# A change to a kernel

A Trainium2 kernel in raw Bass. Each change is traced through the code before it is run; then its result is given, and at the end why.

## The inputs

From the reference program:

~~~python
D_MODEL = 1024
BATCH = 1
SEQ = 512
DEPTH = 2
CHUNK = 64
QBLOCK = 128
EPS = 1e-6
ADA_STD = 0.2
D_FF = 4 * D_MODEL
MIX_A = D_MODEL // 2
POOL_WINDOWS = (2, 4, 8, 16)
POOL_GROUPS = len(POOL_WINDOWS)
POOL_CH = MIX_A // POOL_GROUPS
MIX_B = D_MODEL - MIX_A
SSM_GROUP = 16
SSM_GROUPS = MIX_B // SSM_GROUP
SSM_STATE = 64
DT_MIN = 1e-3
DT_MAX = 1e-1
HEAD_DIM = 64
C_HEADS = (D_MODEL // 2) // HEAD_DIM
D_HEADS = (D_MODEL // 2) // HEAD_DIM
C_W = C_HEADS * HEAD_DIM
D_W = D_HEADS * HEAD_DIM
IDX_HEADS = 8
IDX_DIM = 64
IDX_SCALE = (IDX_HEADS ** -0.5) * (IDX_DIM ** -0.5)
TOPK_MAX = 256
IN_CD_WIDTHS = (C_W, C_W, C_W, IDX_HEADS * IDX_DIM, IDX_DIM, IDX_HEADS, D_W, D_W, D_W)
IN_CD = sum(IN_CD_WIDTHS)
N_EVEN = (DEPTH + 1) // 2
N_ODD = DEPTH // 2
kernel_name = "hybrid_pool_s5_dsa_stickbreak_trunk"
_drawn_inputs = setup_inputs
def setup_inputs(seed: int = 0) -> dict:
    key = jax.random.key(seed)
    ks = jax.random.split(key, 26)
    f32 = jnp.float32
    nrm = lambda k, shape, s: jax.random.normal(k, shape, f32) * s
    D = D_MODEL
    G, P, C = SSM_GROUPS, SSM_STATE, SSM_GROUP
    return {
        "x": nrm(ks[0], (BATCH, SEQ, D), 1.0),
        "c": nrm(ks[1], (BATCH, D), 1.0),
        "norm_g": 1.0 + nrm(ks[2], (DEPTH, 2, D), 0.1),
        "ada_w": nrm(ks[3], (DEPTH, 2, D, 3 * D), ADA_STD * D ** -0.5),
        "ada_b": nrm(ks[4], (DEPTH, 2, 3 * D), 0.01),
        "mlp_w1": nrm(ks[5], (DEPTH, D, D_FF), D ** -0.5),
        "mlp_w2": nrm(ks[6], (DEPTH, D_FF, D), D_FF ** -0.5),
        "ab_w_in": nrm(ks[7], (N_EVEN, D, MIX_A + MIX_B), D ** -0.5),
        "ab_w_out": nrm(ks[8], (N_EVEN, MIX_A + MIX_B, D), (MIX_A + MIX_B) ** -0.5),
        "pool_w": nrm(ks[9], (N_EVEN, POOL_GROUPS, POOL_CH, POOL_CH), POOL_CH ** -0.5),
        "pool_scale": 1.0 + nrm(ks[10], (N_EVEN, MIX_A), 0.1),
        "ssm_lam_re": -0.5 + nrm(ks[11], (N_EVEN, G, P), 0.01),
        "ssm_lam_im": jnp.pi * jnp.arange(P, dtype=f32) + nrm(ks[12], (N_EVEN, G, P), 0.01),
        "ssm_log_dt": jax.random.uniform(ks[13], (N_EVEN, G), f32, math.log(DT_MIN), math.log(DT_MAX)),
        "ssm_b_re": nrm(ks[14], (N_EVEN, G, P, C), (2 * C) ** -0.5),
        "ssm_b_im": nrm(ks[15], (N_EVEN, G, P, C), (2 * C) ** -0.5),
        "ssm_c_re": nrm(ks[16], (N_EVEN, G, C, P), (2 * P) ** -0.5),
        "ssm_c_im": nrm(ks[17], (N_EVEN, G, C, P), (2 * P) ** -0.5),
        "ssm_d": nrm(ks[18], (N_EVEN, MIX_B), 1.0),
        "glu_w": nrm(ks[19], (N_EVEN, MIX_B, MIX_B), MIX_B ** -0.5),
        "glu_b": nrm(ks[20], (N_EVEN, MIX_B), 0.01),
        "cd_w_in": nrm(ks[21], (N_ODD, D, IN_CD), D ** -0.5),
        "cd_w_out": nrm(ks[22], (N_ODD, C_W + D_W, D), (C_W + D_W) ** -0.5),
        "final_g": 1.0 + nrm(ks[23], (D,), 0.1),
    }
def setup_inputs(seed=0):
    import zlib
    import numpy as np
    out = dict(_drawn_inputs(seed))
    spreads = {}
    factors = {'ssm_lam_re': 64.0,
     'ssm_b_re': 3.076,
     'ssm_b_im': 3.373,
     'ssm_c_re': 3.248,
     'ssm_c_im': 3.056,
     'glu_b': 25.979}
    for name, (base, spread) in spreads.items():
        noise = np.random.default_rng([zlib.crc32(name.encode()), seed]).standard_normal(out[name].shape)
        drawn = base * np.exp(spread * noise) if base else spread * noise
        out[name] = __import__('jax').numpy.asarray(drawn.astype(out[name].dtype))
    for name, factor in factors.items():
        out[name] = (out[name] * factor).astype(out[name].dtype)
    return out
~~~

## The kernel

This version passes the check below. Parts that the changes do not touch are left out, as marked.

~~~python
import math
import concourse.bass as bass
from concourse import mybir
ALU = mybir.AluOpType
ACT = mybir.ActivationFunctionType
F32 = mybir.dt.float32
F32R = mybir.dt.float32r
I32 = mybir.dt.int32
AX_X = mybir.AxisListType.X
P = 128
D = 1024
L = 512
KC = D // P
NB = L // P
# ... lines 15 to 17 left out
QUARTERS = 4
QT = FF // QUARTERS // P
EPS = 1e-6
CHUNK = 64
HALF = D // 2
G, S, C = 32, 64, 16
# ... lines 24 to 34 left out
TAKEN = -3.0e38
FAR = 1.0e30
ADA_Q = 3 * D // 4
# ... lines 38 to 43 stand in the diff
    cursor = [(nc.sbuf_base + 63) // 64 * 64]
    def place(name, shape, dt=F32, offset=None):
        size = 4 * math.prod(shape[1:])
        if offset is None:
            offset = cursor[0]
            cursor[0] += (size + 31) // 32 * 32
        return nc.alloc_sbuf_tensor_at(name, shape, dt, offset=offset)
# ... lines 51 to 59 left out
    ada_ring = place("ada_ring", [P, ADA_RING, ADA_Q])
    ada_acc = place("ada_acc", [P, ADA_Q])
    ident = place("ident", [P, P])
    ones = place("ones", [P, P])
    pa = place("pa", [P, P])
    pb = place("pb", [P, 72])
# ... lines 66 to 73 left out
    sumsq_at = cursor[0]
    sumsq = place("sumsq", [P, L])
    sm = place("sm", [P, 32, GT], F32, offset=sumsq_at)
    rstd = place("rstd", [P, L])
    rms_col = small[:, 48:52]
    pool_w_t = place("pool_w_t", [P, 4, P])
    arena = cursor[0]
    assert arena - sumsq_at >= 4 * 10 * P
    def lay(at, name, shape, dt=F32):
        t = place(name, shape, dt, offset=at[0])
# ... lines 84 to 93 left out
    assert at[0] <= h_at + 2 * 4 * KC * L
# ... lines 95 to 103 left out
    assert at[0] <= ada_ring_at + 4 * ADA_RING * ADA_Q
    at = [arena]
    f_at = arena
# ... lines 107 to 114 left out
    ada_first = place("ada_first", [P, ADA_FIRST, D], F32, offset=g_at)
    assert g_at + 4 * ADA_FIRST * D <= at[0]
    raw_bn = place("raw_bn", [GT, 2, 2, S, C], F32, offset=f_at)
# ... lines 118 to 122 left out
    rot_c = lay(at, "rot_c", [P, GT, NRUN])
    rot_s = lay(at, "rot_s", [P, GT, NRUN])
    assert at[0] <= nc.sbuf_usable_end, (at[0], nc.sbuf_usable_end)
    ub = place("ub", [P, 4, RUN, NRUN], F32, offset=toep_at)
    at = [f_at]
# ... lines 128 to 133 stand in the diff
    y_run = place("y_run", [P, G, NRUN], F32, offset=toep_at)
    gate_t = place("gate_t", [P, 4, L], F32, offset=toep_at + 8192)
    c_nat = [place(f"c_nat{i}", [P, 4, 2, S], F32, offset=u_at + 12288 + 2048 * i) for i in range(2)]
    first_wide = [place(f"ada_first_w{i}", [P, 2, D], F32, offset=o)
                  for i, o in enumerate((w_at - 8192, w_at + 8192, w_at + 24576))]
    def first_home(e):
# ... lines 140 to 153 stand in the diff
        return ada_acc[:, g * (BAND + PAD) + BAND:(g + 1) * (BAND + PAD)]
    steps_off = work[3][:, 0:BAND]
    band_tmp = work[3][:, BAND:2 * BAND]
# ... lines 157 to 161 left out
    sq_x = place("sq_x", [P, D], F32, offset=e_at + 8192)
    f_tmp = place("f_tmp", [P, GT, RUN, C], F32, offset=e_at)
    f_tmp_b = place("f_tmp_b", [P, GT, RUN, C], F32, offset=e_at + 8192)
# ... lines 165 to 167 left out
    y_t = place("y_t", [P, 4, L], F32, offset=u_at)
    cat_f = place("cat_f", [P, 4, L], F32, offset=u_at + 8192)
    c_wide = place("c_wide", [P, KC, S], F32, offset=u_at)
# ... lines 171 to 173 left out
    assert at[0] <= u_at + 8192
# ... lines 175 to 179 left out
    ada_l1_ring = lay(at, "ada_l1_ring", [P, 16, ADA_Q])
    assert at[0] <= nc.sbuf_usable_end, (at[0], nc.sbuf_usable_end)
# ... lines 182 to 186 left out
    dsel = lay(at, "dsel", [P, sum((i + 1) * P for i in range(NB))])
# ... lines 188 to 195 left out
    W1 = sum((NB - j) * P for j in range(NB))
    z_at = [0, 4 * P, 7 * P, 9 * P]
    z_sb = [lay(at, f"z_sb{i}", [P, W1]) for i in range(2)]
    z_sb.append(place("z_sb2", [P, W1], F32, offset=sumsq_at))
    sp_sb = [lay(at, f"sp_sb{i}", [P, W1]) for i in range(2)]
    pT = lay(at, "pT", [P, NB, L])
    assert at[0] <= nc.sbuf_usable_end, (at[0], nc.sbuf_usable_end)
    p_at = [0, P, 3 * P, 6 * P]
    wi_row = place("wi_row", [P, L], F32, offset=ada_ring_at)
    probs_b = place("probs_b", [P, 10 * P], F32, offset=ada_ring_at)
# ... lines 206 to 211 left out
    y_out = place("y_out", [P, NB, D], F32, offset=arena)
    g_diag = place("g_diag", [P, KC, P], F32, offset=ada_ring_at + 4 * 10 * P)
    assert ada_ring_at + 4 * (10 + KC) * P <= ada_ring_at + 4 * ADA_RING * ADA_Q
    out_rms = small[:, 56:56 + NB]
    psum = nc.alloc_psum_tensor("psum", [P, 8 * L], F32)
    bank = [psum[:, i * L:(i + 1) * L] for i in range(8)]
    u_dram = nc.dram_tensor("u_scratch", (HALF, L), F32, kind="Internal").ap()
    y_dram = nc.dram_tensor("y_scratch", (HALF, L), F32, kind="Internal").ap()
    def sem(name):
        return nc.alloc_semaphore(name)
    def cols(w, c0, n=SLOT):
# ... lines 223 to 291 left out
    ada_in = [sem(f"ada_in{i}") for i in range(ADA_HOMES)]
    ada_in0 = [sem(f"ada_first_in{i}") for i in range(8)]
    ada_mid_in = [sem(f"ada_mid_in{i}") for i in range(8)]
    ada_used = sem("ada_used")
    ada_used_pe = sem("ada_used_pe")
    ada_sum = sem("ada_sum")
    mods_part = sem("mods_part")
# ... lines 299 to 337 left out
    v_ps = sem("v_ps")
    v_copied = sem("v_copied")
# ... lines 340 to 404 left out
    ADA_STEPS = 8 * 4
    ADA_EARLY = 8 * 2
    ADA_UNITS = {2: (0, 2 * D, HALF), 3: (0, 2 * D + HALF, HALF)}
# ... lines 408 to 419 left out
    def _(sp):
# ... lines 421 to 427 left out
        def load(n, src, q=None):
            if n >= 2:
                sp.wait_ge(lo_ready, n - 1 + (0 if q is None else 8 * q))
# ... lines 431 to 434 left out
        def load_first(e):
            part = D if e < 8 else 0
            if e >= ADA_FIRST + 6:
                sp.wait_ge(ada_used_pe, e - ADA_FIRST - 4)
            sp.dma_start(first_home(e), ada_w[0, 0, e % 8 * P:(e % 8 + 2) * P, part:part + D]
                         .rearrange("(r p) n -> p r n", p=P)).then_inc(ada_in0[e // 2], 16)
        ada_next = [16]
        def more_ada(count):
            for _ in range(count):
                n = ada_next[0]
                a, c0, w = ADA_UNITS[2 + n // 8]
                if n >= 16 + ADA_HOMES:
                    sp.wait_ge(ada_used, n - ADA_HOMES + 1)
                elif n == 16 + ADA_RING:
                    sp.wait_ge(y_ps, 4)
                sp.dma_start(ada_home(n), ada_w[0, a, n % 8 * P:(n % 8 + 1) * P, c0:c0 + w])\
                  .then_inc(ada_in[(n - 16) % ADA_HOMES], 16)
                ada_next[0] += 1
# ... lines 453 to 456 left out
        for e in range(8, ADA_EARLY, 2):
# ... lines 458 to 464 left out
        sp.dma_start(pool_w_t[:, :, :], pool_w[0].rearrange("g c d -> c g d")).then_inc(poolw_in, 16)
# ... lines 466 to 487 left out
        for j in range(8):
            a, c0, w = ADA_UNITS[2 + j // 4]
            sp.dma_start(ada_mid[:, 2 * j:2 * j + 2, :],
                         ada_w[0, a, j % 4 * 2 * P:(j % 4 + 1) * 2 * P, c0:c0 + w].rearrange("(r p) n -> p r n", p=P))\
# ... lines 492 to 500 left out
        more_ada(3)
        load(AB_OUT + 1, slots[AB_OUT + 1])
        more_ada(5)
# ... lines 504 to 522 stand in the diff
                sp.wait_ge(lo_ready, n - 1)
                sp.dma_start(raw[n % 2][:, :, 0:HD + 8], cols(cd_w_in[0], CD["ki"], HD + 8))\
                  .then_inc(raw_in[n % 2], 16)
            else:
                load(n, slots[n])
        with sp.Fori(0, QUARTERS) as q:
            quarter(1, q)
        for half in range(2):
            for b in range(NB):
                sp.wait_ge((fin_act, fin_dve)[b % 2], 2 * half + b // 2 + 1)
                sp.dma_start(out[0][b * P:(b + 1) * P, half * HALF:(half + 1) * HALF],
                             y_out[:, b, half * HALF:(half + 1) * HALF]).then_inc(out_done, 16)
        sp.wait_ge(out_done, 16 * 2 * NB)
    @block.gpsimd
    def _(pool):
        def own(ins):
            pool_n[0] += 1
            ins.then_inc(pool_own, 1)
        def settle():
            pool.wait_ge(pool_own, pool_n[0])
        own(pool.memset(ident[:, :], 0.0))
        own(pool.memset(ones[:, :], 1.0))
        settle()
        pool.affine_select(out=ident[:, :], in_=ident[:, :], compare_op=ALU.not_equal, fill=1.0,
# ... lines 547 to 561 left out
        def square_tile(k, wait):
# ... lines 563 to 565 left out
            if k == 0:
                ins = pool.tensor_tensor(sumsq[:, :], xT[:, k, :], xT[:, k, :], ALU.mult)
            else:
                own(pool.tensor_tensor(work[3][:, 0:L], xT[:, k, :], xT[:, k, :], ALU.mult))
                settle()
                ins = pool.tensor_tensor(sumsq[:, :], sumsq[:, :], work[3][:, 0:L], ALU.add)
            ins.then_inc(sumsq_ready, 1)
            squares[0] += 1
        for k in range(1, SQ):
            pool.wait_ge(square_in, k)
            pool.wait_ge(sumsq_ready, k)
            pool.tensor_tensor(sumsq[:, :], sumsq[:, :], work[1 + 2 * (k % 2)][:, 0:L], ALU.add)\
                .then_inc(sumsq_ready, 1)
        squares[0] = SQ
        def mlp(layer):
            t0 = first_tile[MLP[layer] + 8 * (QUARTERS - 1) + 4]
# ... lines 582 to 592 left out
        def keep_causal(buf, j, signal):
            v = buf[:, z_at[j]:z_at[j] + P]
            ins = pool.affine_select(out=v, in_=v, compare_op=ALU.is_gt, fill=0.0, base=0,
                                     pattern=[[1, P]], channel_multiplier=-1)
            ins.then_inc(signal, 1)
# ... lines 598 to 611 left out
    def _(act):
        def own(ins):
            act_n[0] += 1
            ins.then_inc(act_own, 1)
# ... lines 616 to 627 left out
        def prep(n, q=None):
# ... lines 629 to 635 left out
            act.activation(w_hi[n % 2][:, :, 0:w], raw[n % 2][:, :, 0:w], ACT.Copy).then_inc(hi_ready, 1)
        act.wait_ge(params, 1)
        act.activation(sm[:, 0, :], pb[:, 56:72], ACT.Exp).then_inc(setup_act, 1)
# ... lines 639 to 643 left out
        for k in range(KC):
            act.wait_ge(xT_ps, k + 1)
            act.activation(xT[:, k, :], bank[k % 4], ACT.Copy).then_inc(xT_out, 1)
# ... lines 647 to 651 left out
        def ada_rows_out(u):
            act.wait_ge(ada_used_pe, 8 * u + 8)
            own(act.activation(first_acc[u][:, 0:HALF], bank[4 - 2 * u], ACT.Copy))
            act.activation(first_acc[u][:, HALF:], bank[5 - 2 * u], ACT.Copy).then_inc(ada_row, 1)
            settle()
        def f_out(i):
            act.wait_ge(mats_ps, i + 1)
            dst = (e_re, e_im)[i // 4][:, (i % 4) * 4:(i % 4) * 4 + 4, :]
            act.activation(dst.rearrange("p t n -> p (t n)"), bank[F_BANK[i]], ACT.Copy).then_inc(mats_out, 1)
# ... lines 661 to 679 left out
        act.wait_ge(ada_used_pe, ADA_EARLY)
        prep(1)
        act.wait_ge(params_ps, 2)
        for ri in range(2):
            for g2 in range(2):
                part = slice(S * g2, S * g2 + S)
                own(act.activation(cb[ri][part, :, :],
                                   bank[4 + ri].rearrange("p (t g c) -> p g t c", g=2, c=C)[part, g2], ACT.Copy))
        settle()
        act.sem_inc(c_ready, 1)
        def copy_tile(t, dst, src=None, **kw):
            act.wait_ge(tile_done, t + 1)
            act.activation(dst, bank[t % 4] if src is None else src, ACT.Copy, **kw).then_inc(act_drain, 1)
# ... lines 693 to 717 left out
        for half in range(2):
            mag = sm[:, 5, half * GT // 2:(half + 1) * GT // 2].unsqueeze(2)
            d_ = decay(half).rearrange("p (t k) -> p t k", k=NRUN)
            own(act.activation(d_, mag.to_broadcast([P, GT // 2, NRUN]), ACT.Copy))
            settle()
            act.activation(d_[:, :, 0:1], mag, ACT.Copy, scale=0.0).then_inc(decay_ready, 1)
# ... lines 724 to 729 left out
        for r in range(2):
            copy_tile(first_tile[AB_IN + 2] + r, ua[:, r, :])
        prep(GLU)
        act.wait_ge(mats_ps, 9)
        for q in range(2):
            act.activation(kr[:, q::4, :], kr_part(q).rearrange("p (t n) -> p t n", n=P), ACT.Copy)\
# ... lines 736 to 744 left out
        for r in range(2):
            copy_tile(first_tile[AB_IN + 3] + r, ua[:, 2 + r, :])
        prep(AB_OUT)
        act.preload_act_table(ACT.Gelu_apprx_tanh)
        for half in range(2):
# ... lines 750 to 752 left out
                               bank[b].rearrange("p (g k) -> p g k", k=NRUN), ACT.Gelu_apprx_tanh)\
                   .then_inc(y_copied, 1)
            act.wait_ge(y_copied, 2 * half + 2)
# ... lines 756 to 764 stand in the diff
            act.activation(yg_hi[:, ct, :], y_t[:, ct, :], ACT.Copy).then_inc(gelu_hi, 1)
        act.preload_act_table(ACT.Sigmoid)
        act.wait_ge(ada_used, 16)
        for g in range(4):
            act.wait_ge(pool_ps, g + 1)
            act.activation(h_hi[:, g, :], bank[4 + g], ACT.Identity, scale=pb[:, 16 + g:17 + g])\
               .then_inc(cat_hi, 1)
        for m in range(4):
            t = first_tile[GLU] + m
            act.wait_ge(tile_done, t + 1)
            act.activation(gate_t[:, m, :], bank[t % 4], ACT.Sigmoid, bias=pb[:, 20 + m:21 + m])\
               .then_inc(act_drain, 1)
        for m in range(4):
            act.wait_ge(cat_mid, m + 1)
            act.activation(h_hi[:, 4 + m, :], cat_f[:, m, :], ACT.Copy).then_inc(cat_hi, 1)
        def square_out(k):
            act.wait_ge(dve_drain, drains[first_tile[AB_OUT] + k][1])
            if k == 0:
                act.activation(sumsq[:, :], xT[:, k, :], ACT.Square).then_inc(sumsq_ready, 1)
# ... lines 784 to 795 left out
        def quarter(layer, q, last=False):
            n0, t0 = MLP[layer], first_tile[MLP[layer]]
            a0 = 32 * layer
            for i in range(8):
                if not (last and i == 7):
                    prep(n0 + i + 1, q)
                if i < 4:
                    for r in range(2):
                        t = 2 * i + r
                        act.wait_ge(tile_done, t0 + t + 1 + 16 * q)
                        if t >= 2:
                            act.wait_ge(a_ready, a0 + t - 1 + 8 * q)
                        act.activation(work[t % 2][:, 0:L], bank[(t0 + t) % 4], ACT.Relu)\
                           .then_inc(act_drain, 1)
# ... lines 810 to 816 stand in the diff
        def index_relu(group):
            for cnt in group:
                i, h = INDEX[cnt]
# ... lines 820 to 824 left out
        def out_hi(pair):
            for tile, b, signal in ((pair, 7, oc_ps), (4 + pair, 6, o_ps)):
                act.wait_ge(signal, 2 * pair + 2)
                act.activation(h_hi[:, tile, :], bank[b], ACT.Copy).then_inc(cat_hi, 1)
        def z_copies(step, blocks):
# ... lines 830 to 832 left out
            for j in blocks:
                act.wait_ge(z_ps, NB * step + j + 1)
                act.activation(z[:, z_at[j]:z_at[j] + (NB - j) * P], score_bank(step, j)[:, 0:(NB - j) * P],
                               ACT.Copy).then_inc(z_copied, 1)
# ... lines 837 to 848 left out
        for j, (name, half) in enumerate(cd_slots):
# ... lines 850 to 854 left out
            if name == "ki":
                copy_tile(t0, ki_t[0:HD, :], bank[t0 % 4][0:HD, :])
                own(act.activation(ki_t[HD:, :], bank[t0 % 4][0:HD, :], ACT.Copy))
# ... lines 858 to 868 left out
            else:
                dst = qi_t if name == "qi" else qk[name]
                for r in range(2):
                    copy_tile(t0 + r, dst[:, 2 * half + r, :], scale=HD ** -0.5 if name in ("qd", "qc") else 1.0)
                    if n == index_first and r == 0:
                        act.wait_ge(wi_ps, 1)
                        act.activation(wi_t[:, :, :].rearrange("p b h -> p (b h)"), bank[7][:, 0:NB * 8],
                                       ACT.Copy).then_inc(wi_ready, 1)
                    index_relu(index_group(n, r))
        soft_logs(0)
        for step in range(1, H + 1):
            if step < H:
                z_copies(step, range(2 if step == 1 else NB))
            for n in range(NB):
# ... lines 883 to 886 left out
                act.activation(pT[:, 0:i + 1, i * P:(i + 1) * P],
                               bank[n % 2][:, 0:(i + 1) * P].rearrange("p (j q) -> p j q", q=P),
                               ACT.Copy).then_inc(t_copied, 1)
# ... lines 890 to 896 left out
            for j in range(NB):
                act.wait_ge(r_used, NB * (step - 1) + j + 1)
                v_ = z[:, z_at[j]:z_at[j] + (NB - j) * P]
                act.activation(v_, v_, ACT.Exp).then_inc(w_exp, 1)
# ... lines 901 to 923 left out
    def _(dve):
        def own(ins):
            dve_n[0] += 1
            ins.then_inc(dve_own, 1)
# ... lines 928 to 939 left out
        def ada_step():
# ... lines 941 to 944 left out
            if n < 16:
                dve.wait_ge(ada_mid_in[n // 2], 16)
                row = ada_mid[:, n, :]
            else:
                dve.wait_ge(ada_in[(n - 16) % ADA_HOMES], 16 * ((n - 16) // ADA_HOMES + 1))
                row = ada_home(n)
            if k == 0:
                ins = dve.tensor_scalar(acc[:, 0:w], row, pb[:, 0:1], None, ALU.mult)
            else:
                dve.wait_ge(ada_used, n)
                ins = dve.scalar_tensor_tensor(out=acc[:, 0:w], in0=row, scalar=pb[:, k:k + 1],
                                               in1=acc[:, 0:w], op0=ALU.mult, op1=ALU.add)
            ins.then_inc(ada_used, 1)
        def ada_steps(count):
            for _ in range(count):
                ada_step()
# ... lines 961 to 966 left out
        dve.tensor_copy(c_wide[:, :, 0:1], pb[:, 0:8].unsqueeze(2)).then_inc(c_wide_ready, 1)
# ... lines 968 to 985 left out
        M, A, SB = ALU.mult, ALU.add, ALU.subtract
# ... lines 987 to 1040 left out
        for m in (1, 2, 4):
# ... lines 1042 to 1050 left out
            tt(ni, t1[:, :, 0:m], t2[:, :, 0:m], A)
        ts(pw_ni[:, :, :], pw_im[:, :, :], -1.0, None, M)
        def token_rstd(a):
# ... lines 1054 to 1056 left out
            for b in range(NB):
                dve.tensor_scalar(rstd[:, b * P:(b + 1) * P], ident[:, :], rms_col[:, b:b + 1], None, M)\
                   .then_inc(norm_diag, 1)
        def first_scales():
            dve.wait_ge(ada_sum, 1)
            own(dve.tensor_tensor(mods[:, 0, 8:16], bank[7][:, 0:8], pa[:, 40:48], A))
            settle()
            dve.scalar_tensor_tensor(out=mods[:, 0, 8:16], in0=mods[:, 0, 8:16], scalar=1.0,
                                     in1=pa[:, 0:8], op0=A, op1=M).then_inc(first_scale, 1)
        def first_shifts():
            dve.wait_ge(ada_sum, 2)
            dve.tensor_tensor(mods[:, 0, 0:8], bank[7][:, 8:16], pa[:, 32:40], A).then_inc(mods_ready, 1)
            dve.wait_ge(mods_ready, 1)
            dve.wait_ge(first_scale, 1)
            dve.sem_inc(mods_part, 2)
        def ada_collect(u):
            a, c0, w = ADA_UNITS[u]
            c0, w = c0 // P, w // P
            dve.wait_ge(ada_sum, u + 1)
            dve.tensor_tensor(mods[:, a, c0:c0 + w], bank[7 - u % 2][:, 0:w],
                              pa[:, 32 + a * 24 + c0:32 + a * 24 + c0 + w], A).then_inc(mods_part, 1)
        def ada_scale(a, parts):
            dve.wait_ge(mods_part, parts)
            dve.scalar_tensor_tensor(out=mods[:, a, 8:16], in0=mods[:, a, 8:16], scalar=1.0,
                                     in1=pa[:, a * 8:a * 8 + 8], op0=A, op1=M).then_inc(mods_ready, 1)
            dve.wait_ge(mods_ready, a + 1)
        def ada_gate(a, parts):
            dve.wait_ge(mods_part, parts)
            own(dve.tensor_scalar(mods[:, a, 16:24], mods[:, a, 16:24], 1.0, None, A))
            settle()
# ... lines 1087 to 1096 left out
        tt(bz[1][:, :, :], bz[1][:, :, :], w3, A)
# ... lines 1098 to 1108 left out
        def prep(n, q=None):
            dve.wait_ge(hi_ready, n + 1 + (0 if q is None else 8 * q))
            w = HD + 8 if n == KI else SLOT
            dve.tensor_tensor(w_lo[n % 2][:, :, 0:w], raw[n % 2][:, :, 0:w],
                              w_hi[n % 2][:, :, 0:w].bitcast(F32), SB).then_inc(lo_ready, 1)
        prep(0)
# ... lines 1115 to 1124 stand in the diff
        def modulate(a):
            dve.wait_ge(rstd_ready, a + 1)
            scaled(a, 0)
            for k in range(KC):
# ... lines 1129 to 1131 left out
                dve.scalar_tensor_tensor(out=h_lo[:, k, :], in0=work[k % 4][:, 0:L], scalar=mods[:, a, k:k + 1],
                                         in1=h_hi[:, k, :].bitcast(F32), op0=A, op1=SB).then_inc(h_ready, 1)
# ... lines 1134 to 1136 left out
        for ri in range(2):
            for g2 in range(2):
                part = slice(S * g2, S * g2 + S)
                own(dve.tensor_copy(bd[ri][part, :, g2 * C:(g2 + 1) * C], bz[ri][part, :, :]))
# ... lines 1141 to 1146 left out
        ts(rot_c[:, :, :], rot_s[:, :, :], magic, None, A)
        ts(rot_c[:, :, :], rot_c[:, :, :], -magic, None, A)
# ... lines 1149 to 1158 left out
        for g_, p_first, p_second, op in ((g_re, pw_re, pw_ni, A), (g_ni, pw_ni, pw_re, SB)):
            tt(g_[:, :, :, :], by_channel(cb[0]), by_power(p_first), M)
            for n in (0, GT // 2):
                w = GT // 2
                tt(g_tmp[:, :, :, :], by_channel(cb[1], n, w), by_power(p_second, n, w), M)
                ins = dve.tensor_tensor(g_[:, n:n + w, :, :], g_[:, n:n + w, :, :], g_tmp[:, :, :, :], op)
                if g_ is g_ni and n:
                    ins.then_inc(g_ready, 1)
                else:
                    own(ins)
                    settle()
            if g_ is g_re:
                prep(3)
        dve.wait_ge(rot_sin, 1)
        ts(rot_c[:, :, :], rot_c[:, :, :], -2.0, 1.0, M, A)
        def chain(half):
# ... lines 1175 to 1187 left out
            tt(flat(s_re), flat(s_re), flat(s_t1), A)
            tt(flat(s_im), flat(s_im), flat(s_t2), SB)
            dve.wait_ge(decay_ready, half + 1)
            for s_ in (s_re, s_im):
                own(dve.tensor_tensor_scan(flat(s_), decay(half), flat(s_), 0.0, M, A))
# ... lines 1193 to 1198 left out
            dve.tensor_tensor(flat(s_t2), flat(s_re), flat(s_im), A).then_inc(states, 1)
# ... lines 1200 to 1207 left out
        ada_steps(8)
        prep(AB_OUT)
        ada_steps(4)
        for ct in range(4):
            gelu_low(ct)
        ada_steps(4)
        for g in range(4):
# ... lines 1215 to 1221 stand in the diff
                              gate_t[:, m, :].rearrange("p (j k) -> p j k", j=RUN),
                              y_t[:, m, :].rearrange("p (j k) -> p j k", j=RUN), M).then_inc(cat_mid, 1)
        for m in range(4):
# ... lines 1225 to 1227 left out
        ada_collect(2)
        ada_collect(3)
        ada_gate(0, 4)
        def residual(t, k, a, q=None):
            over = 0 if q is None else q
            dve.wait_ge(tile_done, t + 1 + 16 * over)
            dve.scalar_tensor_tensor(out=xT[:, k, :], in0=bank[t % 4], scalar=mods[:, a, 16 + k:17 + k],
                                     in1=xT[:, k, :], op0=M, op1=A).then_inc(dve_drain, 1)
# ... lines 1236 to 1260 stand in the diff
                        k = e % 8
                        dve.wait_ge(ada_l1[i], 32 * q + 32)
                        src = ada_l1_ring[:, e, :]
# ... lines 1264 to 1270 stand in the diff
                        ins.then_inc(ada_used, 1)
                for r in range(2):
                    t = 2 * i + r
                    if i < 4:
                        dve.wait_ge(act_drain, drains[t0 + t][1] + 8 * q)
                        if t >= 1:
                            dve.wait_ge(a_ready, a0 + t + 8 * q)
                        dve.tensor_tensor(work[2][:, 0:L], work[t % 2][:, 0:L], work[t % 2][:, 0:L], M)\
                           .then_inc(sq_ready, 1)
                        dve.wait_ge(sq_ready, a0 + t + 1 + 8 * q)
                        dve.wait_ge(square_done, a0 + t + 1 + 8 * q)
                        dve.tensor_tensor(a_lo[:, t, :], work[2][:, 0:L], a_hi[:, t, :].bitcast(F32), SB)\
# ... lines 1283 to 1294 stand in the diff
            ada_gate(a, 16)
        token_rstd(2)
        modulate(2)
# ... lines 1298 to 1300 left out
        def index_scores(group):
            for cnt in group:
# ... lines 1303 to 1307 left out
                if h == 0:
                    ins = dve.tensor_scalar(block_score(i), rel, w, None, M)
                else:
                    dve.wait_ge(idx_acc, cnt)
                    ins = dve.scalar_tensor_tensor(out=block_score(i), in0=rel, scalar=w,
                                                   in1=block_score(i), op0=M, op1=A)
                ins.then_inc(idx_acc, 1)
# ... lines 1315 to 1325 left out
        def selected_distances():
# ... lines 1327 to 1333 left out
            for i in range(1, NB):
# ... lines 1335 to 1337 left out
                tt(dsel[:, sel_at[i]:sel_at[i] + w], block_score(i), dist[:, off:off + w], A)
# ... lines 1339 to 1344 left out
        def softplus_sum(head):
            dve.wait_ge(z_soft, head + 1)
            dve.scalar_tensor_tensor(out=sp_sb[head % 2][:, :], in0=z_sb[head % 3][:, :], scalar=0.0,
                                     in1=sp_sb[head % 2][:, :], op0=ALU.max, op1=A).then_inc(sp_diag, 1)
        def score_rows(step):
            for n in range(NB):
# ... lines 1351 to 1355 left out
                dve.scalar_tensor_tensor(out=probs(step, i), in0=dsel[:, sel_at[i]:sel_at[i] + w],
                                         scalar=-SLOPES[step], in1=bank[4 + n % 2][:, 0:w],
                                         op0=M, op1=A).then_inc(s_used, 1)
# ... lines 1359 to 1390 left out
        for step in range(1, H + 1):
# ... lines 1392 to 1398 left out
            for j in range(NB):
                dve.wait_ge(r_ps, NB * (step - 1) + j + 1)
                v_ = zp[:, z_at[j]:z_at[j] + (NB - j) * P]
                dve.tensor_tensor(v_, v_, bank[j % 2][:, 0:(NB - j) * P], SB).then_inc(r_used, 1)
# ... lines 1403 to 1412 left out
        for k in range(KC):
            ins = dve.tensor_scalar(g_diag[:, k, :], ident[:, :], pb[:, 8 + k:9 + k], None, M)
            ins.then_inc(g_diag_ready, 1)
        with dve.Fori(0, QUARTERS - 1) as q:
            quarter(1, q)
        quarter(1, QUARTERS - 1, last=True)
# ... lines 1419 to 1421 left out
        for half in range(2):
            for b in range(1, NB, 2):
                dve.wait_ge(fin_ps, NB * half + b + 1)
                dve.tensor_scalar(y_out[:, b, half * HALF:(half + 1) * HALF], bank[NB * (1 - half) + b],
                                  out_rms[:, b:b + 1], None, M).then_inc(fin_dve, 1)
    @block.tensor
    def _(pe):
        def mm(o, lhsT, rhs, start, stop, **kw):
            return nc.tensor.matmul(o, lhsT, rhs, start=start, stop=stop, **kw)
        def transpose(o, in_):
            n = in_.shape[0]
            return nc.tensor.transpose(o, in_, ident[0:n, 0:n])
        def product(o, w, x_, first, last):
            (w_h, w_l), (x_h, x_l) = w, x_
            mm(o, w_h, x_h, first, False)
            mm(o, w_h, x_l, False, False)
            return mm(o, w_l, x_h, False, last)
# ... lines 1439 to 1452 left out
        def ada_pair(e):
            pe.wait_ge(ada_in0[e // 2], 16)
            for turn in range(2):
                for r in range(2):
                    part = (turn + r) % 2
                    last = mm(bank[4 - 2 * (e // 8) + part][S * r:S * r + S, :], c_wide[:, (e + r) % 8, :],
                              first_home(e)[:, r, part * HALF:(part + 1) * HALF],
                              e % 8 == 0, e % 8 == 6, skip_group_check=True)
                    if turn:
                        last.then_inc(ada_used_pe, 1)
        def ada_columns(u):
# ... lines 1464 to 1466 left out
            for j in range(KC):
                last = mm(bank[7][:, u * 8 + j:u * 8 + j + 1], first_acc[u][:, j * P:(j + 1) * P], ones[:, 0:1],
# ... lines 1469 to 1471 left out
        for k in range(KC):
            if k >= 4:
                pe.wait_ge(xT_out, k - 3)
# ... lines 1475 to 1491 stand in the diff
                    last_ = mm(bank[5][:, b:b + 1], squares[:, b * P:(b + 1) * P], ones[:, 0:1],
                               first and b == 0, not first and b == NB - 1, skip_group_check=True)
                return last_
            pe.wait_ge(sumsq_ready, SQ * a)
            token_sums(sumsq, True)
            pe.wait_ge(last_square, a)
            token_sums(work[2], False).then_inc(norm_sum, 1)
            idle_products(3)
            spread(a)
            idle_products(9)
        def spread(a):
            for b in range(NB):
                pe.wait_ge(norm_diag, NB * a + b + 1)
                last_ = mm(bank[6][:, b * P:(b + 1) * P], ones[:, :], rstd[:, b * P:(b + 1) * P],
                           b == 0, b == NB - 1, skip_group_check=True)
# ... lines 1507 to 1523 left out
        for e in range(10, ADA_EARLY, 2):
# ... lines 1525 to 1536 left out
        def slot_ready(n, q=None):
            pe.wait_ge(lo_ready, n + 1 + (0 if q is None else 8 * q))
        def tile_free(t, q=None):
            if t >= 4:
                by_dve, count = drains[t - 4]
                pe.wait_ge(dve_drain if by_dve else act_drain, count + (0 if q is None else 8 * q))
        def weight(n, k, c0, w=P):
            return w_hi[n % 2][:, k, c0:c0 + w], w_lo[n % 2][:, k, c0:c0 + w]
        def h(k, c0=0, w=L):
            return h_hi[:, k, c0:c0 + w], h_lo[:, k, c0:c0 + w]
# ... lines 1547 to 1551 left out
        def first_tiles(n, t, ready, value, q=None, moving=h):
            for r in range(2):
                tile_free(t + r, q)
            for k in range(8):
                pe.wait_ge(ready, value(k))
# ... lines 1557 to 1560 left out
        def plain_slots(n0, count, ready, base):
            for n in range(n0, n0 + count):
# ... lines 1563 to 1568 left out
        def injections():
            pe.wait_ge(u_in, 16 * RUN)
            pe.wait_ge(mats_out, 8)
            for g in range(G):
                t, p0 = g // 2, S * (g % 2)
                for e_, b0 in ((e_re, 4), (e_im, 6)):
                    o = bank[b0 + t // 8][p0:p0 + S, (t % 8) * NRUN:(t % 8 + 1) * NRUN]
                    last = mm(o, e_[:, t, p0:p0 + S], u_run[:, g, :], True, True)
# ... lines 1577 to 1579 left out
        pe.wait_ge(mods_part, 2)
# ... lines 1581 to 1598 left out
        for t4 in range(GT // 4):
            for b_, g_ in ((bd[0], g_re), (bd[1], g_ni)):
                for q in range(4):
                    t = 4 * t4 + q
                    mm(kr_part(q)[:, t4 * P:(t4 + 1) * P], b_[:, t, :],
                       g_[:, t, 0:RUN, :].rearrange("p m c -> p (m c)"), t4 == 0 and g_ is g_re, False,
                       skip_group_check=True)
        for q in range(4):
            last = mm(kr_part(q).rearrange("p (t n) -> p t n", n=P)[:, :, 0:C],
                      ident[0:2 * C, 0:2 * C], skip_d[:, q::4, :], False, True, skip_group_check=True)
        last.then_inc(mats_ps, 1)
# ... lines 1610 to 1615 stand in the diff
            return bank[2 * (t // 8) + g % 2][:, (t % 8) * NRUN:(t % 8 + 1) * NRUN]
        def toep_outputs(half):
            for g in range(half * GT, (half + 1) * GT):
                mm(y_at(g), toep[:, g, :], u_run[:, g, :], g % GT < 2, False, skip_group_check=True)
        def state_outputs(t):
            for g_, b_ in ((g_re, s_t1), (g_ni, s_t2)):
                for g2 in range(2):
                    part = slice(S * g2, S * g2 + S)
                    last_ = mm(y_at(2 * t + g2)[:, 1:], g_[part, t, 1:, :].rearrange("p m c -> p (m c)"),
                               b_[part, t, 0:NRUN - 1], False, t % 8 == 7 and g_ is g_ni, skip_group_check=True)
                    if t % 8 == 7 and g_ is g_ni:
# ... lines 1627 to 1631 left out
                state_outputs(t)
        half_outputs(0)
        pe.wait_ge(act_drain, drains[first_tile[GLU] - 1][1])
# ... lines 1635 to 1648 stand in the diff
            mm(o[:, PAD:BAND], v_tok[:, 0, d_cols], band(g)[:, PAD:], False, False, skip_group_check=True)
            for b in range(1, NB):
                w = min(BAND, L - b * P)
                last = mm(o[:, b * P:b * P + w], v_tok[:, b, d_cols], band(g)[:, 0:w], False, b == NB - 1,
                          skip_group_check=True)
# ... lines 1654 to 1670 left out
        ada_sums(8 * 3, 2)
        ada_sums(8 * 4, 3)
        for i in range(4):
            n = AB_OUT + i
# ... lines 1675 to 1690 stand in the diff
                slot_ready(n0 + i, q)
                t, moving = t0 + 2 * i, h if i < 4 else a
                if i == 0:
                    first_tiles(n0, t, h_ready, lambda k: 8 * (2 * layer + 1) + k + 1, q)
                elif i == 4:
                    first_tiles(n0 + 4, t, a_ready, lambda k: a0 + k + 1 + 8 * q, q, a)
# ... lines 1697 to 1705 stand in the diff
            for cnt in group:
                i, hh = INDEX[cnt]
                if cnt == 3:
# ... lines 1709 to 1712 left out
                mm(bank[4 + cnt % 4][:, 0:(i + 1) * P], qi_t[p0:p0 + HD, hh // 2, i * P:(i + 1) * P],
# ... lines 1714 to 1719 left out
        def scores(step, n):
# ... lines 1721 to 1727 left out
            mm(bank[4 + n % 2][:, 0:(i + 1) * P], qc[p0:p0 + HD, t, i * P:(i + 1) * P],
               kc[p0:p0 + HD, t, 0:(i + 1) * P], True, True).then_inc(s_ps, 1)
            mm(score_bank(step, n)[:, 0:(NB - j) * P], kd[p1:p1 + HD, t, j * P:(j + 1) * P],
# ... lines 1731 to 1742 left out
        def stick_sums(pr):
            s_ = sp_sb[pr % 2]
            pe.wait_ge(sp_ready, NB * (pr + 1))
            for j in range(NB):
# ... lines 1747 to 1752 left out
                last = mm(o[:, 0:w], tri[:, :], s_[:, z_at[j]:z_at[j] + w], True, j == NB - 1)
                for j2 in range(j + 1, NB):
                    w2 = (NB - j2) * P
                    last = mm(o[:, w - w2:w], ones[:, :], s_[:, z_at[j2]:z_at[j2] + w2], False,
                              j2 == NB - 1)
                last.then_inc(r_ps, 1)
        def outputs(pr):
# ... lines 1760 to 1765 left out
            for j in range(NB):
                last_c = mm(bank[7][po:po + HD, j * P:], vc[:, j, pr * HD:(pr + 1) * HD],
# ... lines 1768 to 1771 left out
                last_d = mm(bank[6][ps_:ps_ + HD, j * P:], vd[:, j, hs * HD:(hs + 1) * HD],
# ... lines 1773 to 1898 left out
~~~

## The check

Each version is built for the chip and then run in the instruction-level simulator with its race detector on. The run must end, and the outputs must be finite and agree with the reference within bounds. A version can fail by a data race, a semaphore race, a deadlock, NaN or inf, wrong values, a read of memory that it has not written, or a refusal by the build. The simulator fills memory that was never written with NaN and refuses most reads of bytes that still belong to an earlier tile.

## Change 1, to the kernel above

~~~diff
--- before.py
+++ after.py
@@ -38,6 +38,7 @@
 ADA_RING = 3
 ADA_FIRST = 8
 ADA_HOMES = 8
+WARM = 10
 def trunk(nc, x, c, norm_g, ada_w, ada_b, mlp_w1, mlp_w2, ab_w_in, ab_w_out, pool_w, pool_scale,
           ssm_lam_re, ssm_lam_im, ssm_log_dt, ssm_b_re, ssm_b_im, ssm_c_re, ssm_c_im, ssm_d,
           glu_w, glu_b, cd_w_in, cd_w_out, final_g, out):
@@ -128,6 +129,7 @@
     ua = lay(at, "ua", [P, 4, L])
     v_tok = place("v_tok", [P, NB, HALF], F32, offset=f_at)
     g_tmp = place("g_tmp", [P, GT // 2, RUN + 1, C], F32, offset=toep_at + 8192)
+    ada_acc_c = place("ada_acc_c", [P, ADA_Q], F32, offset=sumsq_at)
     ada_acc_b = place("ada_acc_b", [P, ADA_Q], F32, offset=at[0])
     kr = lay(at, "kr", [2 * C, GT, P])
     assert at[0] <= g_at
@@ -140,14 +142,19 @@
         if ADA_FIRST <= e < ADA_FIRST + 6:
             return first_wide[(e - ADA_FIRST) // 2][:, :, :]
         return ada_first[:, e % (ADA_FIRST + 6):e % (ADA_FIRST + 6) + 2, :]
+    LATE_FROM = 40
+    LATE_STEPS = {1: range(0, 2), 2: range(2, 5), 3: range(5, 8)}
+    late_done = [43, 44, 47, 48, 49, 52, 53, 54]
     ada_mid = place("ada_mid", [P, 16, HALF], F32, offset=h_at)
     ada_more = place("ada_more", [P, ADA_HOMES - ADA_RING, ADA_Q], F32, offset=g_at)
     assert g_at + 4 * (ADA_HOMES - ADA_RING) * ADA_Q <= toep_at
     def ada_home(n):
+        if n >= LATE_FROM:
+            return ada_ring[:, (n - LATE_FROM) % ADA_RING, :]
         at_ = (n - 16) % ADA_HOMES
         return ada_ring[:, at_, :] if at_ < ADA_RING else ada_more[:, at_ - ADA_RING, :]
     def ada_sum_home(u):
-        return {2: sumsq, 3: rstd}.get(u, ada_acc if u % 2 else ada_acc_b)
+        return {2: sumsq, 3: rstd, 7: ada_acc_c}.get(u, ada_acc if u % 2 else ada_acc_b)
     def band(g):
         return ada_acc[:, g * (BAND + PAD):g * (BAND + PAD) + BAND]
     def first_band(g):
@@ -504,19 +511,32 @@
         load(AB_OUT + 2, slots[AB_OUT + 2])
         more_ada(8)
         load(AB_OUT + 3, slots[AB_OUT + 3])
-        more_ada(16)
-        assert ada_next[0] == 2 * ADA_STEPS - ADA_EARLY
+        more_ada(8)
+        assert ada_next[0] == LATE_FROM
         sp.wait_ge(cat_ready, 8)
-        def quarter(layer, q):
+        def late_row(j):
+            a, c0, w = ADA_UNITS[7]
+            if j < ADA_RING:
+                sp.wait_ge(ada_used, LATE_FROM - ADA_HOMES + j + 1)
+            else:
+                sp.wait_ge(ada_used, late_done[j - ADA_RING])
+            sp.dma_start(ada_home(LATE_FROM + j), ada_w[0, a, j * P:(j + 1) * P, c0:c0 + w])\
+              .then_inc(ada_in[j % ADA_RING], 16)
+        def quarter(layer, q, first=False):
             n0 = MLP[layer]
             for i in range(8):
                 load(n0 + i, w1_src(layer, q, i) if i < 4 else w2_src(layer, q, i - 4), q)
                 if layer == 0:
                     for e in (2 * i, 2 * i + 1):
-                        sp.wait_ge(ada_used, 2 * ADA_STEPS - ADA_EARLY - 16 + e + 1 + 16 * q)
+                        if not first:
+                            sp.wait_ge(ada_used, 2 * ADA_STEPS - ADA_EARLY - 16 + e + 1 + 16 * q)
                         sp.dma_start(ada_l1_ring[:, e, :], ada_src(2 + e // 8, q, e % 8))\
                           .then_inc(ada_l1[i], 16)
-        with sp.Fori(0, QUARTERS) as q:
+                if first:
+                    for j in {0: range(0, 3), 2: range(3, 5), 3: range(5, 8)}.get(i, ()):
+                        late_row(j)
+        quarter(0, 0, first=True)
+        with sp.Fori(1, QUARTERS) as q:
             quarter(0, q)
         for n in range(CD_IN, MLP[1]):
             if n == KI:
@@ -756,9 +776,10 @@
             for i in range(0, RUN, 2):
                 act.dma_start(y_rows(half, i), y_run[i * C:(i + 1) * C, half * GT:(half + 1) * GT, :])\
                    .then_inc(y_out_s[half], 16)
-        for b in range(NB):
-            act.wait_ge(v_ps, NB)
-            act.activation(v_tok[:, b, :], bank[4 + b], ACT.Copy).then_inc(v_copied, 1)
+        for g in range(4):
+            act.wait_ge(v_ps, g + 1)
+            act.activation(v_tok[:, :, g * P:(g + 1) * P], bank[4 + g].rearrange("p (b d) -> p b d", d=P), ACT.Copy)\
+               .then_inc(v_copied, 1)
         act.wait_ge(states, 2)
         for ct in range(4):
             act.wait_ge(y_in[ct // 2], 16 * 2)
@@ -810,7 +831,8 @@
                         act.wait_ge(act_drain, drains[t0 + t][1] + 8 * q)
                         act.activation(a_hi[:, t, :], work[t % 2][:, 0:L], ACT.Square)\
                            .then_inc(square_done, 1)
-        with act.Fori(0, QUARTERS) as q:
+        quarter(0, 0)
+        with act.Fori(1, QUARTERS) as q:
             quarter(0, q)
         token_rms(2, first_tile[CD_IN] - 1)
         modulate(2)
@@ -1115,10 +1137,10 @@
         tt(f_im[:, :, :, :], fb(bz[1]), fp(pw_re), M)
         tt(f_tmp_b[:, :, :, :], fb(bz[0]), fp(pw_im), M)
         dve.tensor_tensor(f_im[:, :, :, :], f_im[:, :, :, :], f_tmp_b[:, :, :, :], A).then_inc(f_ready, 1)
+        first_scales()
         for g in range(1, 4):
             make_band(g)
         dve.sem_inc(bands, 1)
-        first_scales()
         def scaled(a, k):
             dve.scalar_tensor_tensor(out=work[k % 4][:, 0:L], in0=xT[:, k, :], scalar=mods[:, a, 8 + k:9 + k],
                                      in1=bank[6], op0=M, op1=M).then_inc(xn_ready, 1)
@@ -1215,7 +1237,7 @@
             dve.wait_ge(cat_hi, g + 1)
             dve.scalar_tensor_tensor(out=h_lo[:, g, :], in0=bank[4 + g], scalar=pb[:, 16 + g:17 + g],
                                      in1=h_hi[:, g, :].bitcast(F32), op0=M, op1=SB).then_inc(cat_ready, 1)
-        ada_steps(4)
+        ada_steps(3)
         for m in range(4):
             dve.wait_ge(act_drain, drains[first_tile[GLU] + m][1])
             dve.tensor_tensor(cat_f[:, m, :].rearrange("p (k j) -> p j k", j=RUN),
@@ -1236,25 +1258,35 @@
         for i in range(4):
             n = AB_OUT + i
             prep(n + 1)
-            ada_steps((6, 4, 4, 3)[i])
+            ada_steps((5, 3, 3, 2)[i])
             for r in range(2):
                 residual(first_tile[n] + r, 2 * i + r, 0)
-                if r == 0:
-                    ada_collect(4 + i)
-                    if i == 2:
+                if r == 0 and i:
+                    ada_collect(3 + i)
+                    if i == 3:
                         ada_scale(1, 7)
-                    if i == 3:
-                        ada_gate(1, 8)
                 if r == 0 and i < 3:
-                    ada_steps((3, 4, 4)[i])
+                    ada_steps((2, 3, 3)[i])
         token_rstd(1)
         modulate(1)
-        def quarter(layer, q, last=False):
+        def quarter(layer, q, last=False, first=False):
             n0, t0 = MLP[layer], first_tile[MLP[layer]]
             a0 = 32 * layer
             for i in range(8):
                 if not (last and i == 7):
                     prep(n0 + i + 1, q)
+                if first:
+                    for j in LATE_STEPS.get(i, ()):
+                        dve.wait_ge(ada_in[j % ADA_RING], 16 * (3 + j // ADA_RING + 1))
+                        row = ada_home(LATE_FROM + j)
+                        if j == 0:
+                            ins = dve.tensor_scalar(ada_acc_c[:, :], row, pb[:, 0:1], None, M)
+                        else:
+                            dve.wait_ge(ada_used, late_done[j] - 1)
+                            ins = dve.scalar_tensor_tensor(out=ada_acc_c[:, :], in0=row, scalar=pb[:, j:j + 1],
+                                                           in1=ada_acc_c[:, :], op0=M, op1=A)
+                        ins.then_inc(ada_used, 1)
+                        dve.wait_ge(ada_used, late_done[j])
                 if layer == 0:
                     for r in range(2):
                         e = 2 * i + r
@@ -1264,7 +1296,8 @@
                         if k == 0:
                             ins = dve.tensor_scalar(ada_acc[:, :], src, pb[:, 0:1], None, M)
                         else:
-                            dve.wait_ge(ada_used, 2 * ADA_STEPS - ADA_EARLY + e + 16 * q)
+                            late = sum(len(v_) for i_, v_ in LATE_STEPS.items() if i_ <= i) if first else 8
+                            dve.wait_ge(ada_used, LATE_FROM + late + e + 16 * q)
                             ins = dve.scalar_tensor_tensor(out=ada_acc[:, :], in0=src,
                                                            scalar=pb[:, k:k + 1], in1=ada_acc[:, :],
                                                            op0=M, op1=A)
@@ -1283,12 +1316,16 @@
                            .then_inc(a_ready, 1)
                     else:
                         residual(t0 + t, t - 8, 2 * layer + 1, q)
+                if first and i == 3:
+                    ada_collect(7)
+                    ada_gate(1, 8)
                 if layer == 0 and i % 4 == 3:
                     s = i // 4
                     dve.wait_ge(ada_sum, 8 + s + 1 + 2 * q)
                     dve.tensor_tensor(mods[:, 2 + s, bass.ds(q * 6, 6)], bank[7][:, 0:6],
                                       pa[:, bass.ds(q * 6 + 32 + (2 + s) * 24, 6)], A).then_inc(mods_part, 1)
-        with dve.Fori(0, QUARTERS) as q:
+        quarter(0, 0, first=True)
+        with dve.Fori(1, QUARTERS) as q:
             quarter(0, q)
         for a in (2, 3):
             ada_scale(a, 16)
@@ -1475,17 +1512,17 @@
             for b in range(NB):
                 last = transpose(bank[k % 4][:, b * P:(b + 1) * P], x_nat[:, b, k * P:(k + 1) * P])
             last.then_inc(xT_ps, 1)
-        def ada_sums(value, unit, q=None):
-            pe.wait_ge(mods_part, unit if q is not None else max(2, unit - 1))
+        def ada_sums(value, unit, q=None, part=None):
+            pe.wait_ge(mods_part, part if part is not None else unit if q is not None else max(2, unit - 1))
             pe.wait_ge(ada_used, value - ADA_EARLY)
             acc = ada_acc if q is not None else ada_sum_home(unit)
             o = bank[7] if q is not None else bank[7 - unit % 2]
             for j in range(6 if q is not None else ADA_UNITS[unit][2] // P):
                 last = mm(o[:, j:j + 1], acc[:, j * P:(j + 1) * P], ones[:, 0:1], True, True)
             last.then_inc(ada_sum, 1)
-        def idle_products(count):
+        def idle_products(count, o=bank[4]):
             for _ in range(count):
-                mm(bank[4][:, 0:P], ident[:, :], ident[:, :], True, True)
+                mm(o[:, 0:P], ident[:, :], ident[:, :], True, True)
         def norm(a):
             def token_sums(squares, first):
                 for b in range(NB):
@@ -1610,6 +1647,7 @@
         slot_ready(AB_IN + 3)
         for r in range(2):
             tile(AB_IN + 3, first_tile[AB_IN + 3] + r, r)
+        idle_products(WARM, bank[1])
         pe.wait_ge(toep_in, 16 * 2 * RUN)
         def y_at(g):
             t = g // 2
@@ -1635,14 +1673,14 @@
         half_outputs(1)
         pe.wait_ge(inj_read, 2)
         pe.wait_ge(poolw_in, 16)
-        for b in range(NB):
-            for g in range(4):
-                last = mm(bank[4 + b][:, g * P:(g + 1) * P], ua[:, g, b * P:(b + 1) * P], pool_w_t[:, g, :],
-                          g == 0, g == 3, skip_group_check=True)
+        for g in range(4):
+            for b in range(NB):
+                last = mm(bank[4 + g][:, b * P:(b + 1) * P], ua[:, g, b * P:(b + 1) * P], pool_w_t[:, g, :],
+                          b == 0, b == NB - 1, skip_group_check=True)
             last.then_inc(v_ps, 1)
         pe.wait_ge(bands, 1)
-        pe.wait_ge(v_copied, NB)
         for g in range(4):
+            pe.wait_ge(v_copied, g + 1)
             d_cols = slice(g * P, (g + 1) * P)
             o = bank[4 + g]
             mm(o[:, 0:PAD], v_tok[:, 0, d_cols], first_band(g), True, False, skip_group_check=True)
@@ -1675,16 +1713,15 @@
             slot_ready(n)
             if i == 0:
                 first_tiles(n, first_tile[n], cat_ready, lambda k: k + 1)
-                ada_sums(8 * 5, 4)
             else:
                 for r in range(2):
                     tile(n, first_tile[n] + r, r)
                     if r == 0:
-                        ada_sums(8 * (5 + i), 4 + i)
+                        ada_sums(8 * (4 + i), 3 + i)
         norm(1)
         def a(k):
             return a_hi[:, k, :], a_lo[:, k, :]
-        def quarter(layer, q):
+        def quarter(layer, q, first=False):
             n0, t0 = MLP[layer], first_tile[MLP[layer]]
             a0 = 32 * layer
             for i in range(8):
@@ -1697,9 +1734,13 @@
                 else:
                     for r in range(2):
                         tile(n0 + i, t + r, r, q, moving)
+                if first and i == 3:
+                    ada_sums(ADA_EARLY + late_done[7], 7)
                 if layer == 0 and i % 4 == 3:
-                    ada_sums(2 * ADA_STEPS + 8 * (i // 4 + 1) + 16 * q, 8 + i // 4 + 2 * q, q)
-        with pe.Fori(0, QUARTERS) as q:
+                    ada_sums(2 * ADA_STEPS + 8 * (i // 4 + 1) + 16 * q, 8 + i // 4 + 2 * q, q,
+                             7 if first and i == 3 else None)
+        quarter(0, 0, first=True)
+        with pe.Fori(1, QUARTERS) as q:
             quarter(0, q)
         norm(2)
         def index_products(group):
~~~

### Trace

1. Hunks in order.
- `WARM = 10`: a constant.
- SBUF: `ada_acc_c` [P, 768] at `sumsq_at`, in the place of `ada_acc` for unit 7. `LATE_FROM`, `LATE_STEPS` and `late_done` are added. `ada_home(n >= 40)` uses the three `ada_ring` slots.
- SP: `more_ada(8)` replaces `more_ada(16)`; `late_row` loads on `ada_in[0..2]`; quarter 0 is peeled and drops its `ada_used` wait before `ada_l1_ring` writes.
- ACT: `v_tok` is copied per group g after `v_ps >= g + 1`, from banks 4..7; quarter 0 is peeled.
- DVE: `first_scales` moves ahead of the bands; step counts change; unit 7 moves into quarter 0; quarter 0 is peeled.
- PE: `ada_sums` gains `part`; `idle_products` gains a bank, and ten products go to bank 1; the pool products loop g outside b; `v_copied` is waited per group; the ada sums shift by one tile group.

2. Step totals. The old count is 8+4+4+4+(6+4+4+3)+(3+4+4) = 48. The new one is 16+3+(5+3+3+2)+(2+3+3) = 40, which is `LATE_FROM`. At i=1 PE waits for 40-16 = 24; DVE has done 19+5+2 = 26 before or around that point, so unit 4 (n=16..23) is whole. At i=3 it waits for 40, and the steps before `residual` at i=3 reach 32+3+3+2 = 40. Closed.

3. Do the late counts interleave correctly? i=0: e=0,1 give 41, 42. i=1: late 0,1 give 43, 44, then e=2,3 give 45, 46. i=2: late 2..4 give 47..49, then 50, 51. i=3: late 5..7 give 52..54, then 55, 56. This equals `late_done`. The `e` wait at e=2 is 40+2+2 = 44, at e=4 it is 49, at e=6 it is 54, and at e=15 it is 40+8+15 = 63. All are met by the preceding step.

4. Late loads. n=16..39 puts three loads on each `ada_in`, value 48. Late j=0 waits for 16*4 = 64, j=3 for 80, j=6 for 96. SP issues j=0 after `ada_used >= 33`, which frees slot 0 (n=32). It issues j=3 after 43, and that DVE step had waited for 64. No two in-flight DMAs share a semaphore. PE's unit 7 sum waits for 70-16 = 54 and `mods_part >= 6`, reached by collects 2..6 after the first 2. The `part` of 7 for unit 8 holds back until collect 7. Closed.

5. `ada_acc_c` takes 3072 bytes, over `sumsq` (2048) and the first 1024 of `rstd`. Its first write is in quarter 0 at i=1, after `modulate(1)` has waited `rstd_ready >= 2`, behind the norm that reads both. The next printed use of `sumsq` belongs to norm 2. DVE has waited in `ada_collect(7)` for the PE read by then. The exact increment of `rstd_ready` is left out.

6. The removed SP wait on `ada_l1_ring`. The old one demanded `ada_used >= 33 + e` in quarter 0. Now e=0,1 sit behind `lo_ready` for the slot two back only, where DVE has done 26 steps. Whether these ring slots lie over `ada_more` depends on lines 175 to 179, which are left out. It stays open.

7. The per-group `v_tok` copy. The allocation reads `at = [f_at]`, directly followed by `ua = lay(at, "ua", [P, 4, L])`, then `v_tok = place("v_tok", [P, NB, HALF], F32, offset=f_at)`. `lay` places at `at[0]`, so `ua` and `v_tok` are the same 8192 bytes per partition. Is `ua` dead when `v_tok` is first written?
PE now runs, for g outer and b inner, `mm(bank[4 + g][:, b * P:(b + 1) * P], ua[:, g, b * P:(b + 1) * P], ...)`, then increments `v_ps` after each g.
ACT runs `act.wait_ge(v_ps, g + 1)` and writes `v_tok[:, :, g * P:(g + 1) * P]`.
For g=0, ACT is released at `v_ps = 1`. It writes bytes 2048b + [0, 512) for b = 0..3, which are `ua[:, b, 0:128]`. PE has still to read `ua[:, 1, 0:128]` (bytes 2048..2559) at g=1, b=0, and the like for g=2 and g=3.

8. Could some other wait order this? ACT's earlier waits (`y_copied`, DMA issue) depend on PE's `half_outputs`, before the pool products, not after them. PE waits for `v_copied` only after all sixteen products. The old `act.wait_ge(v_ps, NB)` ahead of every copy was the ordering for this overlap, and it is gone. At g=1 ACT writes 512..1023 of each 2048, still ahead of g=2 reads of `ua[:, 2, 128:256]`. Only the g=3 copy is safe. The Trainium skill's overview of the architecture says engines run in parallel and only semaphores order them. The race holds on every schedule as a missing order, and it may spoil values as well.

9. Banks in this stretch: ACT reads bank 4+g while PE writes 5+g, and the band products wait for `v_copied >= g + 1` before writing bank 4+g. No collision there.

10. `idle_products(WARM, bank[1])` writes bank 1 after the AB_IN+3 tiles. If AB_IN is slots 0..3 with two tiles each, tile 5 sits in bank 1 and ACT drains it into `ua[:, 1, :]`. `tile_free` for tile 7 waits only for tile 3. Whether lines 1581 to 1598 wait for that drain is not printed. If they do not, this is another unordered pair. `first_scales` moved up waits `ada_sum >= 1`; that it needs nothing from the bands is not contradicted by the printed lines.

11. Weighing. The late-step arithmetic and semaphores close. The certain fault is the `v_tok`/`ua` overlap: ACT's write after `v_ps >= 1` against PE's reads of `ua` for g = 1..3, with no order. The open points in steps 6 and 10 would mostly be races too. The forecast is that the race detector reports a data race on SBUF.

Verdict before the run: it fails with a data race (chance of passing: 4 in 100).

### Result

The version failed with a data race.

~~~text
RaceCondition: Single-core race (core 0)
WRITE(v_tok_109) without proper synchronization with prior op READ(ua_108) which is PE instruction #563, but this WRITE is only synchronized with PE instructions through #562.
Prior Instruction I-4768 :  PE Matmult out=[dt.float32@psum_set+2560:[[4096, 128], [1, 128]]] in=[dt.float32@pool_w_t_76_set+128:[[512, 128], [1, 128]], dt.float32@ua_108_set+512:[[2048, 128], [1, 128]]] start_tensor_calc=True stop_tensor_calc=False tile_size=(128, 128) tile_position=(0, 0) 
Current Instruction I-1104 : ACT Activation wait:S[v_ps]>=1 out=[dt.float32@v_tok_109_set:[[2048, 128], [512, 4], [1, 128]]] in=[dt.float32@psum_set+2048:[[4096, 128], [1, 512]], 0, 1, 0] func=ActivationFunctionType.Copy  update:S[v_copied]++1
~~~

## Trying a fix

Steps 7 and 8 found this fault. PE #563 is the g=1, b=0 product, reading `ua_108_set+512`; I-1104, released by `S[v_ps]>=1`, is ordered only through #562, the last g=0 product. Storing `v_tok` group-major confines each copy to the `ua[:, g, :]` already read, keeping the per-group waits.

~~~diff
--- before.py
+++ after.py
@@ -779,5 +779,5 @@
         for g in range(4):
             act.wait_ge(v_ps, g + 1)
-            act.activation(v_tok[:, :, g * P:(g + 1) * P], bank[4 + g].rearrange("p (b d) -> p b d", d=P), ACT.Copy)\
+            act.activation(v_tok[:, g, :], bank[4 + g], ACT.Copy)\
                .then_inc(v_copied, 1)
         act.wait_ge(states, 2)
@@ -1682,11 +1682,10 @@
         for g in range(4):
             pe.wait_ge(v_copied, g + 1)
-            d_cols = slice(g * P, (g + 1) * P)
             o = bank[4 + g]
-            mm(o[:, 0:PAD], v_tok[:, 0, d_cols], first_band(g), True, False, skip_group_check=True)
-            mm(o[:, PAD:BAND], v_tok[:, 0, d_cols], band(g)[:, PAD:], False, False, skip_group_check=True)
+            mm(o[:, 0:PAD], v_tok[:, g, 0:P], first_band(g), True, False, skip_group_check=True)
+            mm(o[:, PAD:BAND], v_tok[:, g, 0:P], band(g)[:, PAD:], False, False, skip_group_check=True)
             for b in range(1, NB):
                 w = min(BAND, L - b * P)
-                last = mm(o[:, b * P:b * P + w], v_tok[:, b, d_cols], band(g)[:, 0:w], False, b == NB - 1,
+                last = mm(o[:, b * P:b * P + w], v_tok[:, g, b * P:(b + 1) * P], band(g)[:, 0:w], False, b == NB - 1,
                           skip_group_check=True)
             last.then_inc(pool_ps, 1)
~~~

Copy g now writes bytes 2048g to 2048g+2047, exactly `ua[:, g, :]`, whose four reads precede `v_ps >= g + 1`. The three band products read the same values at their new places, and no count or allocation moves. A left-out reader of `v_tok` in the old layout would give wrong values. The larger risk is a hidden fault in the peeled quarter, above all the dropped `ada_used` wait before `ada_l1_ring`, whose placement is not printed. Chance of passing: 72 in 100.

The patched version passed the check.

The patched version passed in the simulator and was not run on a chip. The regrouped `v_tok` cures the fault: each copy lands on `ua` bytes whose reads `v_ps` has counted. It adds no wait and gives up neither the per-group overlap nor any part of the change. The "three band products" of the try are three calls in the code; with b from 1 to 3 they make five products for each group. The pass shows no hidden fault in the peeled quarter, but no run tested a hunk alone, so the dropped `ada_used` wait is not proven by itself.

## Why change 1 failed

The rule comes from the Trainium skill's architecture overview: engines run in parallel, and unsynchronised access to the same memory is a real hazard. Before the change, `act.wait_ge(v_ps, NB)` held every copy back until all sixteen pool products had been done, so the shared bytes were dead at the first write. A chip could feed overwritten `ua` to PE under the changed order (not run).

The trace in hindsight. The forecast before the first run was right, and steps 7 and 8 decided it.

Step 4 is false in "holds back until collect 7": collect 6 already brings `mods_part` to 7, and collect 7 makes it 8. Its "reached by collects 2..6" for `mods_part >= 6` is off by one as well: collects 2..5 after the first 2 already give 6. Part 7 protects unit 6's result in bank 7, while unit 7 uses bank 6.

Step 6 is false in "behind `lo_ready` for the slot two back only": the last `more_ada` load, n = 39, had already made SP wait for `ada_used >= 32`.

Steps 6 and 10 rested on left-out lines. The patched version keeps both the dropped wait and the ten products in bank 1, and the check objected to neither.

To carry over. When a producer's signal is split so that a consumer on another engine starts after the first part, compare the byte range of the consumer's output with the inputs the producer has still to read; the old full-count wait may have protected that overlap.
